# A change to a kernel

A Trainium2 kernel in raw Bass. Each change is traced through the code before it is run; then its result is given, and at the end why.

## The inputs

From the reference program:

~~~python
D_MODEL = 1024
BATCH = 1
SEQ = 256
DEPTH = 2
CHUNK = 64
POOL_WIDTH = D_MODEL // 4
POOL_WINDOWS = (2, 4, 8, 16)
POOL_GROUPS = len(POOL_WINDOWS)
POOL_GROUP_DIM = POOL_WIDTH // POOL_GROUPS
CONV_WIDTH = D_MODEL // 4
CONV_KERNEL = 31
ATTN_HEADS = 8
HEAD_DIM = 64
ATTN_WIDTH = ATTN_HEADS * HEAD_DIM
N_BRANCH = 3
Q_BLOCK = 128
D_FF = 2816
N_EXPERTS = 8
TOP_K = 2
D_FF_EXPERT = 3584
EPS = 1e-6
N_DENSE = (DEPTH + 1) // 2
N_MOE = DEPTH // 2
OFF_POOL = 0
OFF_CONV = OFF_POOL + POOL_WIDTH
OFF_Q = OFF_CONV + 2 * CONV_WIDTH
OFF_K = OFF_Q + ATTN_WIDTH
OFF_V = OFF_K + ATTN_WIDTH
OFF_F = OFF_V + ATTN_WIDTH
OFF_G = OFF_F + ATTN_HEADS
IN_COLS = OFF_G + N_BRANCH * D_MODEL
kernel_name = "hybrid_pool_conv_fox_moe_trunk"
_drawn_inputs = setup_inputs
def setup_inputs(seed: int = 0) -> dict:
    key = jax.random.key(seed)
    ks = jax.random.split(key, 32)
    L, D = DEPTH, D_MODEL
    nrm = lambda k, shape, fan_in: jax.random.normal(k, shape, jnp.float32) * (fan_in ** -0.5)
    gain = lambda k, shape: 1.0 + 0.05 * jax.random.normal(k, shape, jnp.float32)
    small = lambda k, shape: 0.02 * jax.random.normal(k, shape, jnp.float32)
    return {
        "x": jax.random.normal(ks[0], (BATCH, SEQ, D), jnp.float32),
        "g_mix": gain(ks[1], (L, D)),
        "w_in": nrm(ks[2], (L, D, IN_COLS), D),
        "b_gate": small(ks[3], (L, N_BRANCH * D)),
        "b_forget": jax.random.uniform(ks[4], (L, ATTN_HEADS), jnp.float32, 1.0, 6.0),
        "pool_w": nrm(ks[5], (L, POOL_GROUPS, POOL_GROUP_DIM, POOL_GROUP_DIM), POOL_GROUP_DIM),
        "pool_scale": gain(ks[6], (L, POOL_WIDTH)),
        "conv_w": nrm(ks[7], (L, CONV_KERNEL, CONV_WIDTH), CONV_KERNEL),
        "conv_b": small(ks[8], (L, CONV_WIDTH)),
        "conv_ln_g": gain(ks[9], (L, CONV_WIDTH)),
        "conv_ln_b": small(ks[10], (L, CONV_WIDTH)),
        "q_norm_g": gain(ks[11], (L, HEAD_DIM)),
        "k_norm_g": gain(ks[12], (L, HEAD_DIM)),
        "w_br_pool": nrm(ks[13], (L, POOL_WIDTH, D), POOL_WIDTH),
        "w_br_conv": nrm(ks[14], (L, CONV_WIDTH, D), CONV_WIDTH),
        "w_br_attn": nrm(ks[15], (L, ATTN_WIDTH, D), ATTN_WIDTH),
        "w_out": nrm(ks[16], (L, D, D), D),
        "g_ffn": gain(ks[17], (L, D)),
        "ffn_w1": nrm(ks[18], (N_DENSE, D, D_FF), D),
        "ffn_w3": nrm(ks[19], (N_DENSE, D, D_FF), D),
        "ffn_w2": nrm(ks[20], (N_DENSE, D_FF, D), D_FF),
        "router_w": nrm(ks[21], (N_MOE, D, N_EXPERTS), D),
        "exp_w1": nrm(ks[22], (N_MOE, N_EXPERTS, D, D_FF_EXPERT), D),
        "exp_w3": nrm(ks[23], (N_MOE, N_EXPERTS, D, D_FF_EXPERT), D),
        "exp_w2": nrm(ks[24], (N_MOE, N_EXPERTS, D_FF_EXPERT, D), D_FF_EXPERT),
    }
def setup_inputs(seed=0):
    import zlib
    import numpy as np
    out = dict(_drawn_inputs(seed))
    spreads = {}
    factors = {'b_gate': 2.678, 'conv_ln_b': 2.748, 'k_norm_g': 3.007}
    for name, (base, spread) in spreads.items():
        noise = np.random.default_rng([zlib.crc32(name.encode()), seed]).standard_normal(out[name].shape)
        drawn = base * np.exp(spread * noise) if base else spread * noise
        out[name] = __import__('jax').numpy.asarray(drawn.astype(out[name].dtype))
    for name, factor in factors.items():
        out[name] = (out[name] * factor).astype(out[name].dtype)
    return out
~~~

## The kernel

This version passes the check below. Parts that the changes do not touch are left out, as marked.

~~~python
from contextlib import ExitStack
import numpy as np
import concourse.bass as bass
from concourse import mybir
F32 = mybir.dt.float32
F32R = mybir.dt.float32r
I32 = mybir.dt.int32
U32 = mybir.dt.uint32
ALU = mybir.AluOpType
ACT = mybir.ActivationFunctionType
AX_X = mybir.AxisListType.X
P = 128
D = 1024
KC = D // P
S = 256
TT = S // P
DEPTH = 2
HEADS = 8
# ... lines 19 to 23 left out
OFF_POOL, OFF_CONV, OFF_Q, OFF_K, OFF_V, OFF_F, OFF_G = 0, 256, 768, 1280, 1792, 2304, 2312
D_FF = 2816
D_EXP = 3584
EXPERTS = 8
EXTRA_JOBS = 3
EPS = 1e-6
# ... lines 30 to 42 stand in the diff
DENSE_PIECES = 3 * DENSE_BLOCKS
EXP_BLOCKS = D_EXP // 512
JOB_PIECES = 6 * EXP_BLOCKS
WIDE = 3
BASE = [0, MIX_PIECES + DENSE_PIECES]
DENSE0 = MIX_PIECES
MOE0 = BASE[1] + MIX_PIECES
UNITS = 37
ACT_UNITS = [0, 1, 3, 8] + list(range(9, 21))
DVE_UNITS = [2, 4, 5, 6, 7] + list(range(21, 37))
UNIT_PIECE = list(range(21)) + [21] * 4 + [22] * 4 + [23] * 2 + [24] * 2 + list(range(25, 29))
UNIT_BANK = [0, 1, 2, 4, 5, 0, 1, 2, 4] + [u % 3 for u in range(9, UNITS - 1)] + [1]
# ... lines 55 to 70 left out
def pieces_of_mixer(l, w_in, w_br_pool, w_br_conv, w_br_attn, w_out):
    win = w_in[l].rearrange("(k p) n -> p k n", p=P)
    wout = w_out[l].rearrange("(k p) n -> p k n", p=P)
# ... lines 74 to 80 stand in the diff
    assert len(out) == MIX_PIECES
    return out
def trunk(nc, xt, consts, params, w_in, w_br_pool, w_br_conv, w_br_attn, w_out,
          ffn_w1, ffn_w3, ffn_w2, exp_w1, exp_w3, exp_w2, out):
    with ExitStack() as ctx:
        def sb(name, shape, dt=F32):
            return ctx.enter_context(nc.sbuf_tensor(name, shape, dt))
        def sem(name):
# ... lines 89 to 97 stand in the diff
            def nb(name, shape, dt=F32R):
                return normed.enter_context(nc.sbuf_tensor(name, shape, dt))
            wfH = nb("wf_high", [P, SMALL])
            wfL = nb("wf_low", [P, SMALL])
            hH = nb("h_high", [P, KC, S])
            hL = nb("h_low", [P, KC, S])
        sb("fill_wf", [P, 2 * SMALL - 48])
# ... lines 105 to 113 left out
        warm, root2, rtok = misc[:, 0:1], misc[:, 2:4], misc[:, 4:6]
        f8 = rinv[0:8, S:2 * S]
        with ExitStack() as mix:
            def mb(name, shape, dt=F32):
                return mix.enter_context(nc.sbuf_tensor(name, shape, dt))
            fg = mb("fg", [P, 6, TT * HEADS])
# ... lines 120 to 129 left out
            vt = mb("vt", [P, TT, 512])
# ... lines 131 to 145 left out
        with ExitStack() as dense_:
            def db(name, shape, dt=F32):
                return dense_.enter_context(nc.sbuf_tensor(name, shape, dt))
# ... lines 149 to 180 left out
        jobf = sb("jobf", [P, 16])
        jobi = sb("jobi", [P, 16], I32)
        gcol = sb("gate_column", [P, TT])
# ... lines 184 to 190 stand in the diff
            dve_step act_step wf_high wf_low zeros par_in tables ones_set f_raw f_copied d_y
            d_scaled d_silu d_mult d_high d_low d_res
            r_logits r_lg r_exp r_pick r_rank x_turned x_copied xg_turned ht_high ht_low
# ... lines 194 to 197 left out
        raw_in = [sem(f"raw_in{i}") for i in range(RING)]
        def C(i, n=1):
            return cst[:, i:i + n, :].rearrange("p a b -> p (a b)")
        def A(l, i, n=1):
            return par[:, l, i:i + n]
        ident = C(C_IDENT)
        def fold(ap, k):
            return ap.rearrange("p (k n) -> p k n", k=k)
        def num(c, r):
            return c if isinstance(r, int) and r == 0 else r * RING + c
        def unit_ready(eng, l, u):
            if UNIT_LAST[u]:
                eng.wait_ge(s["used"], BASE[l] + UNIT_PIECE[u] + 1)
            else:
                eng.wait_ge(s["unit_part"], PARTS * l + UNIT_LAST[:u + 1].count(False))
        def x_ready(eng, nn, m):
            if nn == 0:
                eng.wait_ge(x_in[m], 16)
            elif nn == 2:
# ... lines 217 to 242 stand in the diff
            sp.dma_start(par[:, 0, 0:A_POOLW], params[:, 0, 0:A_POOLW]).then_inc(s["gains_in"], 16)
# ... lines 244 to 253 stand in the diff
            for l in range(DEPTH):
                for n, (src, k) in enumerate(pieces_of_mixer(l, w_in, w_br_pool, w_br_conv, w_br_attn, w_out)):
                    if l or n:
                        load_piece(sp, BASE[l] + n, 0, src, k)
                    if l == 0 and n == 1:
                        sp.dma_start(par[:, 0, A_POOLW:], params[:, 0, A_POOLW:]).then_inc(s["par_in"], 16)
                        sp.dma_start(par[:, 1, :], params[:, 1, :]).then_inc(s["par_in"], 16)
                    if l == 0 and n == 2:
                        sp.dma_start(cst[:], consts).then_inc(s["const_in"], 16)
                if l == 0:
                    load_piece(sp, DENSE0, 0, d1[:, :, 0:S], KC)
                    load_piece(sp, DENSE0 + 1, 0, d3[:, :, 0:S], KC)
                    def pair(i):
                        for u in range(2):
                            c = DENSE0 + 2 + 3 * u
                            at = bass.ds(i * (2 * S) + (u + 1) * S, S)
# ... lines 270 to 312 left out
        def _(pool):
# ... lines 314 to 321 left out
            for l in range(DEPTH):
# ... lines 323 to 326 left out
                for m in range(4):
                    pool.wait_ge(s["unit_used_dve"], len(DVE_UNITS) * l + DVE_UNITS.index(25 + m) + 1)
                    dst = hf[:, 2 * m:2 * m + 2, :]
                    nc.gpsimd.tensor_tensor(dst, dst, gate[:, 8 + 2 * m:8 + 2 * m + 2, :],
                                            ALU.add).then_inc(s["two_merged"], 1)
# ... lines 332 to 334 left out
            pool.wait_ge(s["unit_used_dve"], len(DVE_UNITS) + DVE_UNITS.index(33) + 1)
# ... lines 336 to 341 left out
        def _(act):
# ... lines 343 to 348 left out
            def x_scaled(nn, m):
# ... lines 350 to 356 left out
                squares(nn, m)
                if nn == 1:
                    return
                for k in (2 * m, 2 * m + 1):
                    ins = nc.scalar.activation(xgf[:, k, :], xT[:, k, :], ACT.Copy, scale=A(1, A_GFFN + k))
                ins.then_inc(s["xg_full"], 1)
# ... lines 363 to 369 stand in the diff
                                     scale=1.0 / D).then_inc(s["norm_root"], 1)
                for c in ahead:
                    split_high(act, c)
                for g in range(4):
                    act.wait_ge(s["norm_h"], 8 * nn + 2 * g + 2)
                    nc.scalar.activation(hH[:, 2 * g:2 * g + 2, :], hf[:, 2 * g:2 * g + 2, :],
# ... lines 376 to 382 stand in the diff
                    unit_ready(act, l, u)
                    for m in range(2):
                        g = 2 * (u - P_GATE) + m
                        ins = nc.scalar.activation(gate[:, g, :], bank[UNIT_BANK[u]][:, m * S:m * S + S], ACT.Tanh,
                                                   bias=half[:, g:g + 1], scale=0.5)
                    ins.then_inc(s["unit_used_act"], 1)
                def attn_out(c):
# ... lines 390 to 392 left out
                    nc.scalar.activation(attn[c % 2], bank[7][:, 0:S], ACT.Copy).then_inc(s["values_copied"], 1)
                def attn_high(c):
                    act.wait_ge(s["values_copied"], 4 * l + c + 1)
                    nc.scalar.activation(yH[:, 4 + c, :], attn[c % 2], ACT.Copy).then_inc(s["y_high_done"], 1)
# ... lines 397 to 400 left out
                for n in range(3, MIX_PIECES):
                    if n in (16, 18, 20, 22):
# ... lines 403 to 406 left out
                        nc.scalar.activation(probT[:], bank[6][:, 0:384], ACT.Copy).then_inc(s["prob_t_out"], 1)
                        nc.scalar.activation(probT_odd[:, 0:128], bank[6][:, 384:512], ACT.Copy).then_inc(s["prob_t_out"], 1)
                        nc.scalar.activation(probT_odd[:, 128:384], bank[7][:, S:2 * S], ACT.Copy).then_inc(s["prob_t_out"], 1)
# ... lines 410 to 416 left out
                    if n == 6:
# ... lines 418 to 420 left out
                        nc.scalar.activation(fg[:, 3, :], fg[:, 2, :], ACT.Ln, bias=C(C_ONES)[:, 0:1]).then_inc(s["act_step"], 1)
                    if n == 5:
                        nc.scalar.activation(identr[:], ident, ACT.Copy).then_inc(s["consts_r"], 1)
                        nc.scalar.activation(maskr[:], C(C_MASK), ACT.Copy).then_inc(s["consts_r"], 1)
                    if n == 13:
                        act.wait_ge(s["pooled_ready"], l + 1)
                        nc.scalar.activation(pooled, fold(bank[3][:], 2), ACT.Copy).then_inc(s["pool_in_ready"], 1)
                    if n == 15:
                        act.wait_ge(s["y_full"], 2 * l + 1)
                        nc.scalar.activation(yH[:, 0:2, :], yf[:], ACT.Copy).then_inc(s["y_high_done"], 1)
# ... lines 431 to 439 left out
                    if n == 23:
# ... lines 441 to 443 left out
                        nc.scalar.activation(yH[:, 2:4, :], yf[:], ACT.Copy).then_inc(s["y_high_done"], 1)
# ... lines 445 to 447 left out
                    if 7 <= n <= 10:
                        u = n - 3
                        unit_ready(act, l, u)
                        nc.scalar.activation(qsq[:, u % 2, :], bank[UNIT_BANK[u]][:], ACT.Square).then_inc(s["qk_sq"], 1)
                    split_high(act, b + n)
                    if n in (3, 4):
                        u = n - 3
                        unit_ready(act, l, u)
# ... lines 456 to 463 stand in the diff
                        unit_ready(act, l, 3)
                        nc.scalar.activation(cs[:].rearrange("p c t -> p (c t)"), bank[UNIT_BANK[3]][:], ACT.Tanh,
                                             scale=0.5).then_inc(s["unit_used_act"], 1)
                    if 8 <= n <= 11:
                        u = n - 4
                        act.wait_ge(s["qk_stats"], 4 * l + u - P_Q + 1)
                        if u > P_Q:
                            act.wait_ge(s["unit_used_dve"], len(DVE_UNITS) * l + DVE_UNITS.index(u - 1) + 1)
# ... lines 472 to 475 left out
                    if n == 11:
                        unit_ready(act, l, P_POOL)
                        nc.scalar.activation(pt_, fold(bank[UNIT_BANK[P_POOL]][:], 2), ACT.Copy).then_inc(s["unit_used_act"], 1)
                    if n == 12:
                        act.wait_ge(s["bias_sum"], l + 1)
                        nc.scalar.activation(crow[0:64, :], bank[6][0:64, 0:384], ACT.Copy).then_inc(s["bias_high"], 1)
# ... lines 482 to 533 left out
            def experts():
# ... lines 535 to 551 left out
                def gathers_out(ns, p, first=GATHER_BANKS):
                    for n in ns:
                        low, g = GATHER_PARTS[n]
                        act.wait_ge(s["m_gather"], p * 8 + (n + 1))
                        dst = (hgL if low else hgH)[:, 2 * g:2 * g + 2, :]
# ... lines 557 to 575 left out
                def job(j, p, b):
                    r0, c = j * EXP_BLOCKS, MOE0
                    first = isinstance(j, int) and j == 0
# ... lines 579 to 628 left out
                squares(0, m)
            act.wait_ge(s["first_in"], 16)
            nc.scalar.activation(wh[0][:, 0:PIECE // 2], raw[0][:, 0:PIECE // 2], ACT.Copy).then_inc(s["first_high"], 1)
# ... lines 632 to 645 stand in the diff
        def _(dve):
            steps = [0]
            def step(ins):
                ins.then_inc(s["dve_step"], 1)
                steps[0] += 1
# ... lines 651 to 658 stand in the diff
                dve.wait_ge(s["norm_step"], nn + 1)
                def low(g):
                    dve.wait_ge(s["h_high_done"], 4 * nn + g + 1)
                    nc.vector.tensor_tensor(hL[:, 2 * g:2 * g + 2, :], hf[:, 2 * g:2 * g + 2, :],
                                            hH[:, 2 * g:2 * g + 2, :].bitcast(F32),
# ... lines 664 to 670 stand in the diff
                    if k >= 3 and k % 2:
                        low(k // 2 - 1)
                low(3)
            def x_scaled_low(nn, m):
                dve.wait_ge(s["xg_high"], 4 * nn + m + 1)
                for k in (2 * m, 2 * m + 1):
                    ins = nc.vector.scalar_tensor_tensor(
                        out=yL[:, k, :], in0=xT[:, k, :], scalar=A(nn // 2, (A_GMIX, A_GFFN)[nn % 2] + k),
                        in1=yH[:, k, :].bitcast(F32), op0=ALU.mult, op1=ALU.subtract)
                ins.then_inc(s["xg_low"], 1)
            def mixer(l):
                b = BASE[l]
                norm(2 * l)
# ... lines 684 to 691 stand in the diff
                    for c, k in taps[tapped[0]:tapped[0] + n]:
                        tapped[0] += 1
                        w = A(l, A_CONVW + c * TAPS + k)
                        if k == 0:
                            step(nc.vector.tensor_scalar(cv[:, c, :], zp[:, c, 0:S], w, A(l, A_CONVB + c), ALU.mult, ALU.add))
# ... lines 697 to 702 left out
                        else:
                            ins.then_inc(s["ln_taps"], 1)
# ... lines 705 to 709 left out
                def head_norm(h):
# ... lines 711 to 713 left out
                    for t, (a, z) in enumerate(((0, 128), (128, 384))):
                        nc.vector.tensor_scalar(prob[:, h % 2, a:z], prob[:, h % 2, a:z], pinv[:, h % 2, t:t + 1],
                                                None, ALU.mult).then_inc(s["prob_done"], 1)
                def branch(u):
                    br, m = divmod(u - 21, 4)
                    unit_ready(dve, l, u)
                    dst = hf[:, 2 * m:2 * m + 2, :]
# ... lines 721 to 724 left out
                    ins.then_inc(s["unit_used_dve"], 1)
# ... lines 726 to 750 left out
                for n in range(3, MIX_PIECES):
# ... lines 752 to 775 left out
                    if n == 22:
# ... lines 777 to 783 left out
                        for c in range(CONVC):
                            nc.vector.tensor_scalar(cv[:, c, :], cv[:, c, :], A(l, A_LNB + c), None,
                                                    ALU.add).then_inc(s["ln_v"], 1)
                    if n == 23:
# ... lines 788 to 792 left out
                        nc.vector.tensor_scalar(yf[:], cs[:], 0.5, None, ALU.mult).then_inc(s["y_full"], 1)
                        dve.wait_ge(s["y_high_done"], 6 * l + HIGH_ORDER[2])
                        nc.vector.tensor_tensor(yL[:, 2:4, :], yf[:], yH[:, 2:4, :].bitcast(F32),
                                                ALU.subtract).then_inc(s["y_low_done"], 1)
# ... lines 797 to 805 left out
                    if n == 26:
# ... lines 807 to 809 left out
                        merged_low(1)
                        branch(31)
                        merged_low(2)
# ... lines 813 to 822 stand in the diff
                        nc.vector.tensor_scalar(fg[:, 4, :], fg[:, 0, :], 0.0, None, ALU.min).then_inc(s["f_soft"], 1)
                    split_low(dve, b + n)
                    if n == 6:
                        dve.wait_ge(s["unit_used_act"], len(ACT_UNITS) * l + ACT_UNITS.index(3) + 1)
                        step(nc.vector.tensor_scalar(cs[:], cs[:], 0.5, 0.5, ALU.mult, ALU.add))
                        stepped()
                        nc.vector.tensor_tensor(zp[:, :, PAD:], cs[:], fold(bank[UNIT_BANK[2]][:], 2),
                                                ALU.mult).then_inc(s["unit_used_dve"], 1)
                        dve.wait_ge(s["unit_used_dve"], len(DVE_UNITS) * l + 1)
                    if 8 <= n <= 11:
                        u = n - 4
                        dve.wait_ge(s["qk_root"], 4 * l + u - P_Q + 1)
                        step(nc.vector.reciprocal(rinv[:], rt[:]))
                        stepped()
                        nc.vector.scalar_tensor_tensor(
                            out=qk[:, 2 * (u - P_Q):2 * (u - P_Q) + 2, :], in0=fold(bank[UNIT_BANK[u]][:], 2),
                            scalar=A(l, A_QG if u < P_K else A_KG), in1=fold(rinv[:], 2),
                            op0=ALU.mult, op1=ALU.mult).then_inc(s["unit_used_dve"], 1)
                    if n == 9:
                        dve.wait_ge(s["act_step"], 2 * l + 2)
                        dve.wait_ge(s["nlf_zero"], l + 1)
                        for at in (0, 32):
                            nc.vector.tensor_tensor(nlf[:, :, at:at + 8], fg[:, 3, :].rearrange("p (t h) -> p t h", t=TT),
                                                    fg[:, 4, :].rearrange("p (t h) -> p t h", t=TT),
                                                    ALU.subtract).then_inc(s["nlf_in"], 1)
                        nc.vector.tensor_tensor(sel8[:], ident[:, 0:8], ident[:, 32:40],
                                                ALU.add).then_inc(s["head_rows"], 1)
                    if n == 12:
                        dve.wait_ge(s["bias_high"], l + 1)
                        nc.vector.tensor_tensor(crow[32:64, :], bank[6][32:64, 0:384], crow[32:64, :].bitcast(F32),
                                                ALU.subtract).then_inc(s["bias_low"], 1)
# ... lines 854 to 864 left out
            def dense():
                norm(1)
                def block_steps(par_, before, last=False, first=False):
                    if last:
                        dve.wait_ge(s["d_low"], before)
                    if first:
                        both = rinv[:, 0:S].unsqueeze(1).to_broadcast([P, 2, S])
                        dve.wait_ge(s["used"], DENSE0 + 2)
                        for m, b in enumerate((0, 2)):
                            at = slice(m * S, m * S + S)
# ... lines 875 to 902 left out
                for m in range(4):
                    if m < 3:
                        dve.wait_ge(s["d_y"], m + 1)
                    else:
                        dve.wait_ge(s["used"], BASE[1])
                    nc.vector.tensor_tensor(xT[:, 2 * m:2 * m + 2, :], xT[:, 2 * m:2 * m + 2, :], fold(bank[4 + m][:], 2),
                                            ALU.add).then_inc(s["d_res"], 1)
# ... lines 910 to 915 left out
            def ht_low(f):
# ... lines 917 to 919 left out
                nc.vector.scalar_tensor_tensor(out=htL[:, t, cols], in0=bank[XG_BANKS[f]][:], scalar=rtok[:, t:t + 1],
                                               in1=htH[:, t, cols].bitcast(F32), op0=ALU.mult,
                                               op1=ALU.subtract).then_inc(s["ht_low"], 1)
            def route():
# ... lines 924 to 930 stand in the diff
                dve.wait_ge(s["norm_step"], 4)
                dve.wait_ge(s["r_logits"], 1)
                for t in range(TT):
                    step(nc.vector.tensor_scalar(lg[:, t, :], bank[7][:, 8 * t:8 * t + 8], rtok[:, t:t + 1], None, ALU.mult))
# ... lines 935 to 940 left out
                nc.vector.tensor_tensor(wt[:, 0, :], top[:, :, 1], top[:, :, 0], ALU.subtract).then_inc(s["r_lg"], 1)
# ... lines 942 to 949 left out
                nc.vector.tensor_tensor(sel, pick[:, 0], pick[:, 1], ALU.add).then_inc(s["r_pick"], 1)
# ... lines 951 to 1013 left out
            def add_rows(count, q):
                dve.wait_ge(s["m_comb"], count + q + 1)
                dst = xacc[:, q // 2, 512 * (q % 2):512 * (q % 2) + 512]
                nc.vector.tensor_tensor(dst, dst, bank[COMBINE_BANKS[q]][:], ALU.add).then_inc(s["m_add"], 1)
            def experts():
# ... lines 1019 to 1021 left out
                def mult(count, up_done, a):
# ... lines 1023 to 1038 left out
                def job(j, p, b):
                    r0, c = j * EXP_BLOCKS, MOE0
                    first = isinstance(j, int) and j == 0
# ... lines 1042 to 1052 left out
                    for i in range(WIDE):
# ... lines 1054 to 1071 left out
                        if i == 1:
                            make_perm(perm[:, :, b * P:b * P + P], j + 2, "m_perm")
                            make_perm(permC, j, "m_permc")
                            nc.vector.tensor_copy(gcol[:].unsqueeze(2), jobs[:, 2, :, bass.ds(j, 1)]).then_inc(s["m_gate"], 1)
# ... lines 1076 to 1098 left out
            nc.vector.memset(wh[5][:, 0:512].bitcast(F32), 0.0).then_inc(s["ones_set"], 1)
            dve.wait_ge(s["gains_in"], 16)
            for m in range(4):
                if m == 2:
                    dve.wait_ge(s["first_high"], 1)
                    nc.vector.tensor_tensor(wl[0][:, 0:PIECE // 2], raw[0][:, 0:PIECE // 2], wh[0][:, 0:PIECE // 2].bitcast(F32),
                                            ALU.subtract).then_inc(s["first_low"], 1)
# ... lines 1106 to 1115 stand in the diff
                mixer(l)
                dense() if l == 0 else experts()
        @block.tensor
        def _(pe):
            def keep_awake(count, b, lhs, rhs):
                for i in range(count):
                    pe.matmul(bank[b][:], lhs, rhs, start=True, stop=True)
            def norm_stats(nn):
                pe.wait_ge(s["square_sums"], 3 * nn + 3)
# ... lines 1125 to 1138 stand in the diff
                    ins = pe.transpose(bank[b][:, at + 8 * t:at + 8 * t + 8], f8[:, t * P:t * P + P], C(C_IDENT)[0:8, 0:8])
                ins.then_inc(s[name], 1)
            def bank_free(l, u):
                v = UNIT_BEFORE[u]
# ... lines 1143 to 1149 stand in the diff
                    if m and between:
# ... lines 1151 to 1164 stand in the diff
                pe.wait_ge(s["squares"], 12 + m + 1)
                for k in (2 * m, 2 * m + 1):
                    for t in range(TT):
                        ins = pe.matmul(bank[(3, 6)[t]][:, 0:1], hf[:, k, t * P:t * P + P], ones[:, 0:1],
                                        start=k == 0, stop=k == KC - 1)
                return ins
            def turn_group(src, b, f, name):
# ... lines 1172 to 1180 left out
                pe.wait_ge(s["xg_full"], 2)
                for f in range(2):
                    turn_group(xgf, XG_BANKS[f], f, "xg_turned")
# ... lines 1184 to 1191 stand in the diff
                                pe.wait_ge(s["xg_low"], 8 * l + k // 2 + 1)
                            at = slice(t * P, t * P + P)
                            ins = products(pe, dst[t], [(yH[:, k, at], yL[:, k, at], H[:, k, :], L[:, k, :])],
                                           start=k == 0, stop=k == KC - 1)
                        return ins
                    pe.wait_ge(*((s["split_done"], b + 1) if l else (s["first_low"], 1)))
                    for ks in (range(4), range(4, 6), range(6, KC)):
# ... lines 1199 to 1204 left out
                def norm_column():
                    if l == 0:
                        pe.wait_ge(s["const_in"], 16)
                    pe.wait_ge(s["norm_step"], 2 * l + 1)
# ... lines 1209 to 1217 stand in the diff
                    pe.wait_ge(s["unit_used_act"], len(ACT_UNITS) * l + 4)
                    pe.wait_ge(s["f_soft"], 2 * l + 2)
                    for c in range(2):
# ... lines 1221 to 1237 left out
                def bias_sums():
                    pe.wait_ge(s["nlf_in"], 2 * l + 2)
# ... lines 1240 to 1242 left out
                    pe.matmul(bank[6][0:64, 256:384], nlf[:, 1, :], C(C_UPTO), start=False,
                              stop=True).then_inc(s["bias_sum"], 1)
                def pair_scores(j):
                    pe.wait_ge(s["unit_used_dve"], len(DVE_UNITS) * l + DVE_UNITS.index(P_K + j // 2) + 1)
                    if j == 0:
                        pe.wait_ge(s["bias_low"], l + 1)
                        pe.wait_ge(s["consts_r"], 2 * l + 2)
                        pe.wait_ge(s["head_rows"], l + 1)
                        pe.wait_ge(s["rows_zero"], l + 1)
# ... lines 1252 to 1289 left out
                for n in range(P_BRPOOL):
                    if n == P_V:
                        values_first()
                        continue
                    H, L = take_piece(pe, b + n)
                    if n in (P_V + 1, P_POOL):
                        bank_free(l, n)
                        a_h, a_l = (hH, hL) if n == P_POOL else (yH, yL)
# ... lines 1298 to 1318 stand in the diff
                        pool_means()
                    if n == 10:
                        pool_map()
                    if n == 16:
                        pe.wait_ge(s["y_full"], 2 * l + 1)
                        pe.wait_ge(s["ln_taps"], 2 * l + 2)
# ... lines 1325 to 1335 left out
                for n in range(P_BRPOOL, P_OUT):
                    first, K, units = {P_BRPOOL: (0, 2, 4), P_BRCONV: (2, 2, 4), P_BRATTN: (4, 4, 2), P_BRATTN + 1: (4, 4, 2)}[n]
                    need = {P_BRPOOL: LOW_ORDER[0], P_BRCONV: LOW_ORDER[2], P_BRATTN: 6, P_BRATTN + 1: 6}[n]
                    pe.wait_ge(s["y_low_done"], 6 * l + need)
                    H, L = take_piece(pe, b + n, 0, K)
# ... lines 1341 to 1343 left out
                for n in range(P_OUT, MIX_PIECES):
# ... lines 1345 to 1347 left out
                    H, L = take_piece(pe, b + n)
# ... lines 1349 to 1364 left out
            def dense():
                def up(c, r, b, H_in=hH, L_in=hL, ahead=False):
                    H, L = take_piece(pe, c, r)
                    for ks in ((range(6), range(6, KC)) if ahead else (range(KC),)):
# ... lines 1369 to 1373 left out
                        for m in range(2):
                            for k in ks:
# ... lines 1376 to 1379 left out
                                at = (1 - m if c == DENSE0 + 1 else m) * S
# ... lines 1381 to 1384 left out
                def down(c, r, count, stop=False):
                    gh, gl = (gH2, gL2) if stop else (gH, gL)
                    H, L = take_piece(pe, c, r, 2)
# ... lines 1388 to 1408 left out
            def experts():
                still = hH[:, 0, 0:P], hH[:, 0:2, :].rearrange("p a b -> p (a b)")
                still = hH[:, 0, 0:P], hH[:, 0:2, :].rearrange("p a b -> p (a b)")
# ... lines 1412 to 1415 left out
                token_sums(3).then_inc(s["norm_stats"], 1)
                logits(6)
# ... lines 1418 to 1424 stand in the diff
                sel = [jobs[:, 0, t, 0:8] for t in range(TT)]
                pe.matmul(bank[7][:, 32:40], C(C_BEFORE), sel[0], start=True, stop=True)
# ... lines 1427 to 1444 left out
                def up(c, r, banks, kn, side, gathered=None):
                    for k0 in range(0, KC, kn):
                        if gathered is not None and k0:
                            pe.wait_ge(s["m_gout"], gathered)
                        H, L = take_piece(pe, c, r, kn)
# ... lines 1450 to 1464 left out
                def down(c, r, count, us, start=False, stop=False):
                    for u in us:
                        pe.wait_ge(s["m_low"], count + u // 2)
                        H, L = take_piece(pe, c, r, 2)
# ... lines 1469 to 1570 left out
    return np.ascontiguousarray(np.stack([np.asarray(b, np.float32) for b in blocks], 1))
def channels(a):
    return np.asarray(a).reshape(-1, P).T
def layer_params(i, l):
    out = np.zeros((P, N_PARAM), np.float32)
    def put(at, a):
        out[:, at:at + a.shape[1]] = a
# ... lines 1578 to 1585 left out
    put(A_LNB, channels(i["conv_ln_b"][l]))
    put(A_QG, np.concatenate([i["q_norm_g"][l]] * 2)[:, None])
    put(A_KG, np.concatenate([i["k_norm_g"][l]] * 2)[:, None])
    put(A_BF, np.broadcast_to(np.asarray(i["b_forget"][l])[None, :], (P, HEADS)))
    out[:, A_EPS] = EPS
    out[:, A_EPS64] = EPS * HD
# ... lines 1592 to 1598 stand in the diff
def kernel(**inputs):
    import concourse.bacc as bacc
    from concourse.bass_utils import run_bass_kernel_spmd
    i = {k: np.asarray(v) for k, v in inputs.items()}
    arrays = {
        "xt": np.ascontiguousarray(i["x"][0].T.reshape(KC, P, S).transpose(1, 0, 2)),
        "consts": constants(),
        "params": np.ascontiguousarray(np.stack([layer_params(i, l) for l in range(DEPTH)], 1)),
    }
# ... lines 1608 to 1614 stand in the diff
    return run_bass_kernel_spmd(nc, [arrays], core_ids=[0]).results[0]["out"]
~~~

## The check

Each version is built for the chip and then run in the instruction-level simulator with its race detector on. The run must end, and the outputs must be finite and agree with the reference within bounds. A version can fail by a data race, a semaphore race, a deadlock, NaN or inf, wrong values, a read of memory that it has not written, or a refusal by the build. The simulator fills memory that was never written with NaN and refuses most reads of bytes that still belong to an earlier tile. The race detector takes semaphore waits and drains, with what follows from them, as order. Queue order serves between TensorE's matmuls and transposes, except in the row-tile case below; on another engine it does not order a compute instruction's write after an earlier compute instruction's read, whatever the distance. It also counts as data races, when nothing orders them, two engines on one PSUM bank and 32-partition quadrant, reads included; two matmuls from different row tiles of one tiling mode into one bank and quadrant; and two Pool instructions in which different Q7 cores both read or both write the same 16 partitions, the cores being counted from each operand's start partition. A wait on an engine's compute instruction covers its earlier compute instructions. Most reads of SBUF or PSUM bytes last written under another tensor's name are refused, padding included.

## Change 1, to the kernel above

~~~diff
--- before.py
+++ after.py
@@ -30,13 +30,15 @@
 NEG = -1e30
 RING = 6
 PIECE = 2048
+SLOT = PIECE + 8 * HEADS
 C_IDENT, C_HALVES, C_UPTO, C_ONES, C_AFTER, C_BEFORE, C_MASK, C_IOTA, C_POOL = range(9)
 N_CONST = C_POOL + 3 * len(WINDOWS)
 A_GMIX, A_GFFN, A_BGATE, A_PSCALE, A_CONVW, A_CONVB, A_LNG, A_LNB, A_QG, A_KG, A_BF = (
     0, 8, 16, 40, 42, 104, 106, 108, 110, 111, 112)
-A_EPS, A_EPS64, A_POOLW, A_WF, A_ROUTER = 120, 121, 122, 378, 442
-N_PARAM = A_ROUTER + 56 + P
+A_EPS, A_EPS64, A_POOLW, A_ROUTER = 120, 121, 122, 378
+N_PARAM = A_ROUTER + KC * 8 - 8 + P
 SMALL = 2 * KC * 8 - 8 + P
+ROUTER = KC * 8 - 8 + P
 P_V, P_CONV, P_Q, P_K, P_POOL, P_GATE, P_BRPOOL, P_BRCONV, P_BRATTN, P_OUT = 0, 2, 4, 6, 8, 9, 21, 22, 23, 25
 MIX_PIECES = 29
 DENSE_BLOCKS = D_FF // S
@@ -74,7 +76,7 @@
     attn = w_br_attn[l].rearrange("(k p) n -> p k n", p=P)
     columns = [OFF_V, OFF_V + 256, OFF_CONV, OFF_CONV + 256, OFF_Q, OFF_Q + 256, OFF_K, OFF_K + 256, OFF_POOL]
     columns += [OFF_G + 256 * i for i in range(12)]
-    out = [(win[:, :, c:c + 256], KC) for c in columns]
+    out = [(win[:, :, c:c + 256 + (HEADS if c == OFF_V + 256 else 0)], KC) for c in columns]
     out += [(w_br_pool[l].rearrange("(k p) n -> p k n", p=P), 2), (w_br_conv[l].rearrange("(k p) n -> p k n", p=P), 2)]
     out += [(attn[:, :, 512 * i:512 * i + 512], 4) for i in range(2)]
     out += [(wout[:, :, 256 * i:256 * i + 256], KC) for i in range(4)]
@@ -89,9 +91,9 @@
             return ctx.enter_context(nc.semaphore(name))
         bank = [ctx.enter_context(nc.psum_tensor(f"bank{i}", [P, 512], F32)) for i in range(8)]
         with ExitStack() as loaded:
-            raw = [loaded.enter_context(nc.sbuf_tensor(f"raw{i}", [P, PIECE], F32)) for i in range(RING)]
-        wl = [sb(f"w_low{i}", [P, PIECE], F32R) for i in range(RING)]
-        wh = [sb(f"w_high{i}", [P, PIECE], F32R) for i in range(RING)]
+            raw = [loaded.enter_context(nc.sbuf_tensor(f"raw{i}", [P, SLOT], F32)) for i in range(RING)]
+        wl = [sb(f"w_low{i}", [P, SLOT], F32R) for i in range(RING)]
+        wh = [sb(f"w_high{i}", [P, SLOT], F32R) for i in range(RING)]
         xT = sb("xT", [P, KC, S])
         hf = sb("h_full", [P, KC, S])
         with ExitStack() as normed:
@@ -184,7 +186,7 @@
         gslot = sb("gate_of_slot", [P, 1])
         names = """const_in gains_in first_in first_high first_low high_done split_done used
             squares square_sums norm_stats norm_root norm_h h_high_done h_low_done norm_step norm_row norm_col xg_high xg_low xg_full
-            f_logits f_soft nlf_zero rows_zero nlf_in consts_r head_rows bias_sum bias_high bias_low unit_part ln_taps unit_used_act unit_used_dve
+            f_soft nlf_zero rows_zero nlf_in consts_r head_rows bias_sum bias_high bias_low unit_part ln_taps unit_used_act unit_used_dve
             qk_sq qk_stats qk_root pool_in_ready pooled_ready pool_lin
             y_full y_high_done y_low_done ln_mean ln_zc ln_sq ln_var ln_root ln_v ln_th
             scores max_done exp_done prob_done prob_t prob_t_out pv values_copied two_merged merged merged_high merged_low
@@ -217,26 +219,30 @@
                 eng.wait_ge(s["d_res"], m + 1)
             else:
                 eng.wait_ge(s["unit_used_dve"], len(DVE_UNITS) * (nn // 2) + DVE_UNITS.index(33 + m) + 1)
+        def slot(ring, c):
+            return ring[c % RING][:, 0:SLOT if c in (P_V + 1, BASE[1] + P_V + 1) else PIECE]
         def load_piece(sp, c, r, src, k):
             if not (isinstance(r, int) and c < RING):
                 sp.wait_ge(s["used"], num(c - RING + 1, r))
-            sp.dma_start(fold(raw[c % RING][:], k), src).then_inc(raw_in[c % RING], 16)
+            sp.dma_start(fold(slot(raw, c), k), src).then_inc(raw_in[c % RING], 16)
         def split_high(act, c, r=0):
             act.wait_ge(raw_in[c % RING], r * 16 + 16 * (c // RING + 1))
-            nc.scalar.activation(wh[c % RING][:], raw[c % RING][:], ACT.Copy).then_inc(s["high_done"], 1)
+            nc.scalar.activation(slot(wh, c), slot(raw, c), ACT.Copy).then_inc(s["high_done"], 1)
         def split_low(dve, c, r=0):
             dve.wait_ge(s["high_done"], num(c + 1, r))
-            nc.vector.tensor_tensor(wl[c % RING][:], raw[c % RING][:], wh[c % RING][:].bitcast(F32),
+            nc.vector.tensor_tensor(slot(wl, c), slot(raw, c), slot(wh, c).bitcast(F32),
                                     ALU.subtract).then_inc(s["split_done"], 1)
         def take_piece(pe, c, r=0, k=KC):
             pe.wait_ge(s["split_done"], num(c + 1, r))
-            return fold(wh[c % RING][:], k), fold(wl[c % RING][:], k)
+            return fold(slot(wh, c), k), fold(slot(wl, c), k)
         def products(pe, dst, terms, start=True, stop=True):
             for i, (lh, ll, rh, rl) in enumerate(terms):
                 pe.matmul(dst, lh, rh, start=start and i == 0, stop=False)
                 pe.matmul(dst, lh, rl, start=False, stop=False)
                 last = pe.matmul(dst, ll, rh, start=False, stop=stop and i == len(terms) - 1)
             return last
+        def value_bank(u, t):
+            return (bank[(0, 5)[t]], bank[(1, 6)[t]])[u - P_V]
         block = ctx.enter_context(nc.Block())
         @block.sync
         def _(sp):
@@ -244,10 +250,10 @@
             for m in range(2):
                 sp.dma_start(xT[:, 2 * m:2 * m + 2, :], xt[:, 2 * m:2 * m + 2, :]).then_inc(x_in[m], 16)
             first = w_in[0].rearrange("(k p) n -> p k n", p=P)[:, :, OFF_V:OFF_V + 256]
-            sp.dma_start(fold(raw[0][:], KC)[:, 0:4, :], first[:, 0:4, :]).then_inc(s["first_in"], 16)
+            sp.dma_start(fold(slot(raw, 0), KC)[:, 0:4, :], first[:, 0:4, :]).then_inc(s["first_in"], 16)
             for m in range(2, 4):
                 sp.dma_start(xT[:, 2 * m:2 * m + 2, :], xt[:, 2 * m:2 * m + 2, :]).then_inc(x_in[m], 16)
-            sp.dma_start(fold(raw[0][:], KC)[:, 4:8, :], first[:, 4:8, :]).then_inc(raw_in[0], 16)
+            sp.dma_start(fold(slot(raw, 0), KC)[:, 4:8, :], first[:, 4:8, :]).then_inc(raw_in[0], 16)
             d1 = ffn_w1[0].rearrange("(k p) n -> p k n", p=P)
             d3 = ffn_w3[0].rearrange("(k p) n -> p k n", p=P)
             d2 = ffn_w2[0].rearrange("(b k p) n -> b p k n", p=P, k=2)
@@ -363,7 +369,8 @@
             def small_params(l):
                 act.wait_ge(s["par_in"], 32)
                 nc.scalar.activation(half[:], A(l, A_BGATE, 24), ACT.Copy, scale=0.5).then_inc(s["wf_high"], 1)
-                nc.scalar.activation(wfH[:], A(l, A_WF, SMALL), ACT.Copy).then_inc(s["wf_high"], 1)
+                if l:
+                    nc.scalar.activation(wfH[:, 0:ROUTER], A(l, A_ROUTER, ROUTER), ACT.Copy).then_inc(s["wf_high"], 1)
             def norm(nn, ahead=()):
                 act.wait_ge(s["norm_stats"], nn + 1)
                 nc.scalar.activation(rt[:, 0:S], bank[3][:, 0:S], ACT.Sqrt, bias=A(0, A_EPS),
@@ -376,7 +383,7 @@
                                          ACT.Copy).then_inc(s["h_high_done"], 1)
             def mixer(l):
                 b = BASE[l]
-                norm(2 * l)
+                norm(2 * l, () if l else (2,))
                 if l == 0:
                     act.wait_ge(s["const_in"], 16)
                 def gate_out(u):
@@ -456,8 +463,7 @@
                         act.wait_ge(s["norm_col"], l + 1)
                         for t in range(TT):
                             v0 = 256 * (u - P_V)
-                            ins = nc.scalar.activation(vt[:, t, v0:v0 + 256],
-                                                       bank[(UNIT_BANK[u], 5)[t and u == P_V]][:, t * 256:t * 256 + 256],
+                            ins = nc.scalar.activation(vt[:, t, v0:v0 + 256], value_bank(u, t)[:, 0:256],
                                                        ACT.Copy, scale=rtok[:, t:t + 1])
                         ins.then_inc(s["unit_used_act"], 1)
                     if n == 6:
@@ -632,14 +638,12 @@
             for m in range(2, 4):
                 x_scaled(0, m)
             act.wait_ge(raw_in[0], 16)
-            nc.scalar.activation(wh[0][:, PIECE // 2:], raw[0][:, PIECE // 2:], ACT.Copy).then_inc(s["high_done"], 1)
+            nc.scalar.activation(wh[0][:, PIECE // 2:PIECE], raw[0][:, PIECE // 2:PIECE], ACT.Copy).then_inc(s["high_done"], 1)
             for m in range(2, 4):
                 squares(0, m)
             split_high(act, 1)
             for l in range(DEPTH):
                 small_params(l)
-                if l == 0:
-                    split_high(act, 2)
                 mixer(l)
                 dense() if l == 0 else experts()
         @block.vector
@@ -651,8 +655,9 @@
             def stepped():
                 dve.wait_ge(s["dve_step"], steps[0])
             def small_low(l):
-                dve.wait_ge(s["wf_high"], 2 * l + 2)
-                nc.vector.tensor_tensor(wfL[:], A(l, A_WF, SMALL), wfH[:].bitcast(F32), ALU.subtract).then_inc(s["wf_low"], 1)
+                dve.wait_ge(s["wf_high"], 3)
+                nc.vector.tensor_tensor(wfL[:, 0:ROUTER], A(l, A_ROUTER, ROUTER), wfH[:, 0:ROUTER].bitcast(F32),
+                                        ALU.subtract).then_inc(s["wf_low"], 1)
             def norm(nn):
                 dve.wait_ge(s["norm_root"], nn + 1)
                 nc.vector.reciprocal(rinv[:, 0:S], rt[:, 0:S]).then_inc(s["norm_step"], 1)
@@ -664,7 +669,7 @@
                                             ALU.subtract).then_inc(s["h_low_done"], 1)
                 for k in range(KC):
                     if nn == 0 and k == 4:
-                        small_low(0)
+                        split_low(dve, 2)
                     nc.vector.scalar_tensor_tensor(
                         out=hf[:, k, :], in0=xT[:, k, :], scalar=A(nn // 2, (A_GMIX, A_GFFN)[nn % 2] + k),
                         in1=rinv[:, 0:S], op0=ALU.mult, op1=ALU.mult).then_inc(s["norm_h"], 1)
@@ -684,8 +689,6 @@
                 dve.wait_ge(s["norm_row"], l + 1)
                 nc.vector.tensor_copy(rtok, bank[7][:, 0:TT]).then_inc(s["norm_col"], 1)
                 step(nc.vector.memset(zp[:, :, 0:PAD], 0.0))
-                dve.wait_ge(s["f_raw"], l + 1)
-                nc.vector.tensor_copy(f8, bank[3][0:8, S:2 * S]).then_inc(s["f_copied"], 1)
                 taps = [(c, k) for k in range(TAPS) for c in range(CONVC)]
                 tapped = [0]
                 def run_taps(n):
@@ -813,10 +816,11 @@
                         branch(32)
                         merged_low(3)
                     if n == 5:
-                        dve.wait_ge(s["f_logits"], l + 1)
-                        step(nc.vector.tensor_tensor(
-                            fg[:, 0, :].rearrange("p (t h) -> p t h", t=TT), bank[3][:, 256:272].rearrange("p (t h) -> p t h", t=TT),
-                            A(l, A_BF, 8).unsqueeze(1).to_broadcast([P, TT, HEADS]), ALU.add))
+                        dve.wait_ge(s["unit_used_act"], len(ACT_UNITS) * l + 2)
+                        for t in range(TT):
+                            step(nc.vector.scalar_tensor_tensor(
+                                out=fg[:, 0, t * HEADS:t * HEADS + HEADS], in0=value_bank(P_V + 1, t)[:, 256:256 + HEADS],
+                                scalar=rtok[:, t:t + 1], in1=A(l, A_BF, HEADS), op0=ALU.mult, op1=ALU.add))
                         stepped()
                         nc.vector.scalar_tensor_tensor(out=fg[:, 1, :], in0=fg[:, 0, :], scalar=-1.0, in1=fg[:, 0, :],
                                                        op0=ALU.mult, op1=ALU.max).then_inc(s["f_soft"], 1)
@@ -924,7 +928,7 @@
                 iota8 = C(C_IOTA)[:, 0:8]
                 step(nc.vector.memset(jobs[:], 0.0))
                 step(nc.vector.memset(jobf[:], 0.0))
-                dve.wait_ge(s["f_raw"], 3)
+                dve.wait_ge(s["f_raw"], 1)
                 nc.vector.tensor_copy(f8, bank[7][0:8, S:2 * S]).then_inc(s["f_copied"], 1)
                 dve.wait_ge(s["norm_root"], 4)
                 nc.vector.reciprocal(rtok, root2).then_inc(s["norm_step"], 1)
@@ -1106,10 +1110,9 @@
                 dve.wait_ge(x_in[m], 16)
                 x_scaled_low(0, m)
             dve.wait_ge(s["high_done"], 1)
-            nc.vector.tensor_tensor(wl[0][:, PIECE // 2:], raw[0][:, PIECE // 2:], wh[0][:, PIECE // 2:].bitcast(F32),
+            nc.vector.tensor_tensor(wl[0][:, PIECE // 2:PIECE], raw[0][:, PIECE // 2:PIECE], wh[0][:, PIECE // 2:PIECE].bitcast(F32),
                                     ALU.subtract).then_inc(s["split_done"], 1)
             split_low(dve, 1)
-            split_low(dve, 2)
             for l in range(DEPTH):
                 if l:
                     small_low(l)
@@ -1125,14 +1128,6 @@
                 for k in range(2):
                     ins = pe.matmul(bank[3][:, 0:S], ones[:], hf[:, k, :], start=k == 0, stop=k == 1)
                 ins.then_inc(s["norm_stats"], 1)
-            def small_h(dst, at, nn):
-                terms = []
-                for k in range(KC):
-                    if k % 2 == 0:
-                        pe.wait_ge(s["h_low_done"], 4 * nn + k // 2 + 1)
-                    terms = [(wfH[:, at + 8 * k:at + 8 * k + P], wfL[:, at + 8 * k:at + 8 * k + P], hH[:, k, :], hL[:, k, :])]
-                    ins = products(pe, dst, terms, start=k == 0, stop=k == KC - 1)
-                ins.then_inc(s["f_raw"], 1)
             def small_turn(b, at, count, name):
                 pe.wait_ge(s["f_copied"], count)
                 for t in range(TT):
@@ -1143,7 +1138,7 @@
                 if v is not None:
                     who, name = (ACT_UNITS, "unit_used_act") if v in ACT_UNITS else (DVE_UNITS, "unit_used_dve")
                     pe.wait_ge(s[name], len(who) * l + who.index(v) + 1)
-            def channel_unit(l, u, H, L, act_h, act_l, columns, between=None):
+            def channel_unit(l, u, H, L, act_h, act_l, columns, between=None, rows_ready=None):
                 bank_free(l, u)
                 K = H.shape[1]
                 for m in range(2):
@@ -1151,14 +1146,18 @@
                         between()
                     c0 = columns + m * P
                     for k in range(K):
+                        if rows_ready and m == 0 and k % 2 == 0:
+                            rows_ready(k)
                         ins = products(pe, bank[UNIT_BANK[u]][:, m * S:m * S + S], [
                             (H[:, k, c0:c0 + P], L[:, k, c0:c0 + P], act_h[:, k, :], act_l[:, k, :])],
                             start=k == 0, stop=k == K - 1)
                 ins.then_inc(s["used" if UNIT_LAST[u] else "unit_part"], 1)
             def logits(k):
+                if k == 0:
+                    pe.wait_ge(s["wf_low"], 1)
                 if k % 2 == 0:
                     pe.wait_ge(s["xg_low"], 12 + k // 2 + 1)
-                at = 64 + 8 * k
+                at = 8 * k
                 return products(pe, bank[7][:, S:2 * S], [
                     (wfH[:, at:at + P], wfL[:, at:at + P], yH[:, k, :], yL[:, k, :])], start=k == 0, stop=k == KC - 1)
             def token_sums(m):
@@ -1184,8 +1183,8 @@
             def mixer(l):
                 b = BASE[l]
                 def values_first():
-                    H, L = fold(wh[b % RING][:], KC), fold(wl[b % RING][:], KC)
-                    dst = bank[0][:, 0:256], bank[5][:, 256:512]
+                    H, L = fold(slot(wh, b), KC), fold(slot(wl, b), KC)
+                    dst = [value_bank(P_V, t)[:, 0:256] for t in range(TT)]
                     def part(t, ks):
                         for k in ks:
                             if k % 2 == 0:
@@ -1209,9 +1208,14 @@
                     for t in range(TT):
                         ins = pe.matmul(bank[7][:, t:t + 1], rinv[:, t * P:t * P + P], ident[:, 0:1], start=True, stop=True)
                     ins.then_inc(s["norm_row"], 1)
+                def rows_normed(k):
+                    pe.wait_ge(s["h_low_done"], 8 * l + k // 2 + 1)
                 def q_k_stats(u):
                     if l == 0 and u == P_Q:
                         pe.wait_ge(s["const_in"], 16)
+                    if u == P_Q:
+                        pe.wait_ge(s["unit_used_act"], len(ACT_UNITS) * l + 2)
+                        pe.wait_ge(s["f_soft"], 2 * l + 1)
                     pe.wait_ge(s["qk_sq"], 4 * l + u - P_Q + 1)
                     pe.matmul(bank[6 + u % 2][:], C(C_HALVES), qsq[:, u % 2, :], start=True, stop=True).then_inc(s["qk_stats"], 1)
                 def pool_means():
@@ -1298,21 +1302,18 @@
                         for t in range(TT):
                             if t and n == P_POOL:
                                 q_k_stats(n - 1)
-                            elif t:
-                                norm_column()
-                            ins = products(pe, bank[UNIT_BANK[n]][:, t * 256:t * 256 + 256], [
+                            dst = bank[UNIT_BANK[n]][:, t * 256:t * 256 + 256] if n == P_POOL else value_bank(n, t)[:, 0:256 + HEADS]
+                            ins = products(pe, dst, [
                                 (a_h[:, k, t * P:t * P + P], a_l[:, k, t * P:t * P + P], H[:, k, :], L[:, k, :])
                                 for k in range(KC)])
                         ins.then_inc(s["used"], 1)
+                        if n == P_V + 1:
+                            norm_column()
                     else:
                         if n == P_Q:
                             pe.wait_ge(s["unit_used_act"], len(ACT_UNITS) * l + 1)
-                        channel_unit(l, n, H, L, hH, hL, 0, (lambda: q_k_stats(n - 1)) if 5 <= n <= 7 else None)
-                    if n == P_V + 1:
-                        pe.wait_ge(s["wf_low"], l + 1)
-                        small_h(bank[3][:, S:2 * S], 0, 2 * l)
-                    if n == 2:
-                        small_turn(3, S, l + 1, "f_logits")
+                        channel_unit(l, n, H, L, hH, hL, 0, (lambda: q_k_stats(n - 1)) if 5 <= n <= 7 else None,
+                                     rows_normed if n == P_CONV else None)
                     if n == 9:
                         bias_sums()
                     if n == 9:
@@ -1418,7 +1419,7 @@
                 logits(7).then_inc(s["f_raw"], 1)
                 pe.wait_ge(s["xg_full"], 4)
                 turn_group(xgf, XG_BANKS[2], 2, "xg_turned")
-                small_turn(7, 0, 3, "r_logits")
+                small_turn(7, 0, 1, "r_logits")
                 turn_group(xgf, XG_BANKS[3], 3, "xg_turned")
                 keep_awake(6, 5, *still)
                 pe.wait_ge(s["r_pick"], 1)
@@ -1592,7 +1593,6 @@
     for g in range(4):
         lo, at = HD * (g % 2), A_POOLW + P * (g // 2) + HD * (g % 2)
         out[lo:lo + HD, at:at + HD] = i["pool_w"][l][g]
-    put(A_WF, np.asarray(i["w_in"][l])[:, OFF_F:OFF_G].reshape(KC, P, HEADS).transpose(1, 0, 2).reshape(P, -1))
     if l % 2:
         put(A_ROUTER, np.asarray(i["router_w"][l // 2]).reshape(KC, P, EXPERTS).transpose(1, 0, 2).reshape(P, -1))
     return out
@@ -1608,7 +1608,7 @@
     for name in ("w_in", "w_br_pool", "w_br_conv", "w_br_attn", "w_out", "ffn_w1", "ffn_w3", "ffn_w2",
                  "exp_w1", "exp_w3", "exp_w2"):
         arrays[name] = np.ascontiguousarray(i[name])
-    nc = bacc.Bacc("TRN2", target_bir_lowering=False, num_devices=1)
+    nc = bacc.Bacc("TRN2", target_bir_lowering=False, num_devices=1, dynamic_dma_scratch_size=8192)
     aps = [nc.dram_tensor(n, a.shape, mybir.dt.from_np(a.dtype), kind="ExternalInput").ap() for n, a in arrays.items()]
     out = nc.dram_tensor("out", (1, S, D), F32, kind="ExternalOutput").ap()
     trunk(nc, *aps, out)
~~~

### Trace

1. Hunks in order.
 - Constants: `SLOT` = 2048 + 64 = 2112; `A_WF` gone; `A_ROUTER` = 378, `N_PARAM` = 562, `ROUTER` = 184.
 - `pieces_of_mixer`: the OFF_V+256 piece is 264 columns wide.
 - `raw`, `wl`, `wh` become `[P, SLOT]`.
 - Semaphore `f_logits` removed.
 - `slot()` and `value_bank()` added; load, split and take use `slot`.
 - SP: first loads use `slot(raw, 0)`.
 - ACT: `small_params` writes `wfH` only for l=1; piece 2 is split inside `norm`; values come from banks 0/5 and 1/6; `[PIECE // 2:PIECE]` bounds.
 - DVE: `small_low` waits wf_high 3; `split_low(dve, 2)` moves into `norm(0)` at k=4; the f copy is removed; the forget logits are read from banks 1 and 6; `f_raw` is waited at 1.
 - PE: `small_h` removed; `rows_ready`; `logits` waits wf_low; `norm_column` moved; new waits in `q_k_stats`; `small_turn(7, 0, 1, ...)`.
 - Host: `put(A_WF...)` removed; `dynamic_dma_scratch_size=8192`.

2. Does the wide piece have the right shape everywhere? OFF_V+256 = 2048, and 2048+264 = 2312 = OFF_G, so columns 256..263 are the eight forget columns. Its source is `[P, 8, 264]`, and `fold(slot(raw, c), 8)` of 2112 is also `[P, 8, 264]`. The piece numbers are 1 and BASE[1]+1. DENSE_BLOCKS = 11 gives 33 dense pieces, so BASE[1] = 29+33 = 62 and the second is c=63, ring slot 3. Load, both splits and `take_piece` all go through `slot`. Dense loop pieces start at 29 and end at 61, and expert pieces start at MOE0 = 91, so no static `c` of theirs is 63. The splits of 62 to 64 are in left-out lines; if they call the helpers with those numbers they agree.

3. Do `raw` and `wl` still lie over each other correctly? `raw` is freed when `loaded` closes, then `wl` is allocated, at the same size per buffer. `split_low` writes each element of `wl` where it reads `raw`. All three lists grow equally, so `raw[i]` and `wl[i]` still coincide. The slot 1 tail (2048..2111) is written by piece 1, while piece 7 uses only 2048 columns on every side. No stale tail is read.

4. Space. `raw` shares with `wl`, so growth is 12 × 256 = 3072 bytes per partition. If `par` is sized by `N_PARAM` for two layers it shrinks by 2 × 64 × 4 = 512. Net growth is 2560 bytes, against 8192 fewer bytes of requested DMA scratch. The Trainium skill puts that scratch at 16 KiB per partition for SWDGE rings. The printed DMAs are issued from SP, which is HWDGE and has no SBUF ring. Whether left-out Pool lines issue any cannot be seen. The total cannot be formed, but the change frees more than it takes.

5. Piece 2's split, layer 0. ACT: `high_done` reaches 1 (piece 0) and 2 (piece 1), then in `norm(0, (2,))` the Sqrt increments `norm_root`, then `split_high(act, 2)` gives 3. DVE: `norm_h` for k=0..3 and `low(0)` at k=3, which waits h_high_done 1. Can it cycle? ACT needs only raw_in[2] before its g=0 copy, and that copy needs norm_h 2. DVE then reaches k=4 and waits high_done 3, already passed on ACT. `split_done` becomes 3, in order. SP issues piece 2 without depending on either. No cycle.

6. Who orders `half`, now that nobody waits wf_high in layer 0? ACT writes it before `split_high(2)`. DVE waits high_done 3, which covers ACT's earlier instructions; it then increments `split_done`, PE takes the piece and increments `used` or `unit_part`, and `gate_out` waits by `unit_ready`. Closed through `dve.wait_ge(s["high_done"], ...)`.

7. `wf_high`: layer 0 adds 1; layer 1 adds `half` (2) and `wfH` (3). `small_low(1)` waits 3, then writes `wfL` 0..183. `wf_low` becomes 1 once. `logits(0)` waits 1. For k=7 the slice is 56..183, inside 184 and inside SMALL = 248. `A_ROUTER`+184 = 562 = N_PARAM. The router weights fill 64 columns and zeros the rest, as the sliding window needs. `f_raw` is raised once by `logits(7)`, `f_copied` once, and `small_turn` waits 1. The counts agree.

8. Unit banks. Unit 0 writes banks 0 and 5, columns 0..255; unit 1 writes banks 1 and 6, columns 0..263, a 1056-byte output in a 2048-byte bank. Each group has its own bank, so no start flag clears another open group. ACT reads `value_bank(u, t)[:, 0:256]`, and `vt` gets the same columns. Bank 5 is next written by unit 4, behind `unit_used_act` 16l+1. Closed.

9. Bank 6 in layer 1: could unit 1 hit the dense result still being read by DVE? `xT += fold(bank[4 + m])` raises `d_res`. The x-scaling for nn=2 goes through `x_ready`, which waits d_res m+1, and `values_first` waits xg_low up to 12, reached after the m=3 portion. Unit 1 follows on PE, so the reads of banks 5, 6 and 7 are over. This relies on the scaling helper calling `x_ready` in a left-out line; its DVE partner waits `xg_high`, and DVE's own add precedes it, so a wait on `xg_low` covers that earlier add as well.

10. The new DVE reads, n==5: `in0=value_bank(P_V + 1, t)[:, 256:256 + HEADS]`, `scalar=rtok[:, t:t + 1]`, `in1=A(l, A_BF, HEADS)`. There is one PSUM tensor input and one SBUF tensor, and everything starts at partition 0. They wait unit_used_act 16l+2: ACT raises 1 after unit 0 (n=3) and 2 after unit 1 (n=4), so ACT no longer reads banks 1 and 6. Is `rtok`, written by DVE itself, ordered? ACT waited norm_col l+1 before those reads, so the chain returns to DVE. Both writes to `fg[:, 0]` are steps and `stepped()` counts them both.

11. Next writers of banks 1 and 6. `q_k_stats(4)` writes bank 6+0 = 6, inside unit 5, after waits on unit_used_act 16l+2 and f_soft 2l+1. `f_soft` 2l+1 comes from the `fg[:, 1]` instruction, issued after `stepped()`, so both PSUM reads are complete. Bank 1 is next written by unit 6, later on PE. `q_k_stats(5)` writes bank 7; the `rtok` copy out of it precedes `f_soft` on DVE. The two f_soft increments per layer are both DVE's, in order, so 2l+1 has one meaning.

12. Can the f_soft wait deadlock? PE is in unit 5, whose piece needs DVE's `split_low(b + 5)`, printed after the f block. The f block needs ACT's unit 1, needing PE `used` b+2 and `norm_col`. `norm_col` needs `norm_row`, issued right after unit 1, needing norm_step 2l+1 and const_in. None needs unit 2 or later. SP issues `consts` after piece 2 unconditionally. No cycle.

13. `small_h` used to carry the h_low_done waits. Unit 2 is now the first reader of `hH`/`hL`: `rows_normed(k)` waits 8l+k//2+1 at k=0,2,4,6, giving 1..4 in layer 0 and 9..12 in layer 1. Norms 0, 1 and 2 add four each, so 9..12 is norm 2. m=1 repeats rows already awaited. Bank 3's second half loses its early user; `pool_means` keeps its waits on unit_used_act and f_soft 2l+2, which also cover ACT's earlier Sqrt read.

14. Values. Unit 1 multiplies x·g, unnormalised, by the forget weights; times `rtok` plus bias is the same as the normalised product plus bias. Layout `t * HEADS + h` matches the later `(t h)` view. `f8` is first written in `route` and then read by `small_turn` behind `f_copied`. Left-out `keep_awake` calls could choose a bank between unit 1 and `f_soft`; nothing printed does.

15. Weighing: no fault follows from the printed lines. The riskiest access is the DVE read of banks 1 and 6 after ACT. It is opened by unit_used_act 16l+2 and closed against PE by `pe.wait_ge(s["f_soft"], 2 * l + 1)`. What remains is unseen: the smaller scratch, and left-out uses of banks 5 and 6 or of whole ring buffers. The forecast is a pass.

Verdict before the run: it passes the check (chance of passing: 83 in 100).

### Result

The version passed the check. It also gave the right result on a Trainium2 chip.

## Why change 1 passed

A near version failed with a data race:

~~~text
PsumBankConflict: PSUM bank conflict (core 0): DVE READ(bank1) and the earlier Activation READ(bank1) both use PSUM bank 1, partitions 0-31, and nothing orders them: the earlier instruction is Activation instruction #28 and engine DVE is only synchronized with Activation instructions through #27.
Prior Instruction I-1142 : ACT Activation wait:S[norm_col]>=1 out=[dt.float32@vt_set+256:[[1024, 128], [1, 256]]] in=[dt.float32@bank1_set:[[512, 128], [1, 256]], 0, dt.float32@misc_set+4:[[8, 128], [1, 1]], 0] func=ActivationFunctionType.Copy 
[cut]
~~~

From that version to this one:

~~~diff
--- before.py
+++ after.py
@@ -817,5 +817,5 @@
                         merged_low(3)
                     if n == 5:
-                        unit_ready(dve, l, P_V + 1)
+                        dve.wait_ge(s["unit_used_act"], len(ACT_UNITS) * l + 2)
                         for t in range(TT):
                             step(nc.vector.scalar_tensor_tensor(
~~~

The place most easily broken is unit 1's product. Two engines now read it: ACT copies `value_bank(u, t)[:, 0:256]` into `vt`, and DVE takes columns 256 to 263 as forget logits. The columns are disjoint, but the bank and partitions are the same.

The deciding rule, stated in the check and in the Trainium skill's PSUM page, is that two engines on one bank and 32-partition quadrant conflict, reads included. The line that keeps them apart is `dve.wait_ge(s["unit_used_act"], len(ACT_UNITS) * l + 2)`. ACT raises that count only on its last copy of each unit, so 16l+2 means both bank 1 and bank 6 have been read.

The near version had `unit_ready(dve, l, P_V + 1)` there. That waits for PE's product to finish and says nothing of ACT. The message fits exactly: DVE's READ(bank1) against ACT instruction #28, which reads bank 1 into `vt_set+256` with the scale at `misc_set+4`, the t=0 copy. DVE was synchronized with ACT only through #27. On the other side, PE's wait on `f_soft` 2l+1 holds bank 6 until DVE has read it.

The trace in hindsight. The forecast was right. Step 10 decided it by tying unit_used_act 16l+2 to ACT's two units, and step 15 named this same DVE read as the riskiest access. Step 11 closed the other side with `f_soft` 2l+1. 

Steps 2, 4, 9 and 14 rested in part on left-out lines: the splits of pieces 62 to 64, the total space and any Pool DMA, the scaling helper's `x_ready`, and the `keep_awake` banks. The pass settles these for the simulator and the build. The right result on a chip supports the smaller scratch there too. The near version was not run on a chip; the Trainium skill reports ScalarE and VectorE reads of one bank and quadrant colliding on trn2.

To carry over. When a change gives a PSUM bank and 32-partition quadrant a second reader on another engine, check that waits or drains, with what follows from them, order the two reads, and not just each read after the matmul, even if their columns are disjoint. Then check that the bank's next writer waits for the new reader.
